# A change to a kernel

A Trainium2 kernel in raw Bass. Each change is traced through the code before it is run; then its result is given, and at the end why.

## The inputs

From the reference program:

~~~python
D_MODEL = 1024
BATCH = 1
SEQ = 512
DEPTH = 2
D_MLSTM = D_MODEL
N_MLSTM_HEADS = 4
MLSTM_HEAD_DIM = D_MLSTM // N_MLSTM_HEADS
D_CONV = D_MODEL
N_CONV_GROUPS = 8
D_MIX = D_MLSTM + D_CONV
D_IN_PROJ = 2 * D_MLSTM + 2 * D_CONV
MLSTM_CONV_K = 4
CONFORMER_CONV_K = 31
CHUNK = 128
D_FF = 4 * D_MODEL
N_ADA = 6
EPS = 1e-6
DEPTH_2 = 1
HEAD_DIM = 64
A_HEADS = 8
A_KV_HEADS = 2
IDX_HEADS = 8
IDX_DIM = 64
TOPK_MAX = 256
B_HEADS = 8
B_KV_HEADS = 2
WINDOW = 128
Q_BLOCK = 128
D_FF_2 = 4 * D_MODEL
ROPE_THETA = 10000.0
RMS_EPS = 1e-6
LN_EPS = 1e-6
A_Q = A_HEADS * HEAD_DIM
A_KV = A_KV_HEADS * HEAD_DIM
IDX_Q = IDX_HEADS * IDX_DIM
B_Q = B_HEADS * HEAD_DIM
B_KV = B_KV_HEADS * HEAD_DIM
SPLIT_SIZES = (A_Q, A_KV, A_KV, IDX_Q, IDX_DIM, IDX_HEADS, B_Q, B_KV, B_KV, D_MODEL, D_MODEL)
D_IN = sum(SPLIT_SIZES)
_drawn_inputs = setup_inputs
def setup_inputs(seed=0):
    out = dict(first_inputs(seed))
    for name, value in second_inputs(seed + 1).items():
        if name != "x":
            out[name + "_2"] = value
    return out
def setup_inputs(seed=0):
    import zlib
    import numpy as np
    out = dict(_drawn_inputs(seed))
    spreads = {}
    factors = {'b_conv_m': 4.332,
     'g_mh': 3.299,
     'b_dw': 3.629,
     'b_cn': 6.398,
     'attn_norm_w_2': 5.682,
     'idx_k_norm_w_2': 8.0,
     'idx_k_norm_b_2': 8.0,
     'sinks_2': 33.28,
     'mlp_norm_w_2': 3.331,
     'final_norm_w_2': 8.011}
    for name, (base, spread) in spreads.items():
        noise = np.random.default_rng([zlib.crc32(name.encode()), seed]).standard_normal(out[name].shape)
        drawn = base * np.exp(spread * noise) if base else spread * noise
        out[name] = __import__('jax').numpy.asarray(drawn.astype(out[name].dtype))
    for name, factor in factors.items():
        out[name] = (out[name] * factor).astype(out[name].dtype)
    return out
~~~

## The kernel

This version passes the check below. Parts that the changes do not touch are left out, as marked.

~~~python
from contextlib import ExitStack
import numpy as np
import concourse.bass as bass
from concourse import mybir
ALU = mybir.AluOpType
ACT = mybir.ActivationFunctionType
F32 = mybir.dt.float32
F32R = mybir.dt.float32r
P = 128
T = 512
D = 1024
NT = D // P
LAYERS = 2
HEADS = 4
BLK = T // P
FF = 4
EPS = 1e-6
DVE_GROUP = 21
NEG = -1e30
# ... lines 20 to 27 stand in the diff
AHEAD = 3
I_GLU, I_XM, I_V, I_Q, I_K, I_GATE, I_Z, I_OUT, I_FF = 0, 16, 24, 26, 28, 30, 32, 40, 56
FF_CHUNKS = 16
LAYER_CHUNKS = I_FF + FF * FF_CHUNKS
GATE_CHUNKS = (I_GATE, I_GATE + 1)
O_GLU, O_XM, O_V, O_Q, O_K, O_VT, O_Z, O_HEAD, O_OUTH, O_FF = 0, 16, 24, 32, 40, 48, 56, 64, 80, 88
FF_TILES = 16
LAYER_TILES = O_FF + FF * FF_TILES
ADA_FIRST, ADA_GLU, ADA_UNITS, ADA_GROUP = 4, 8, 12, 3
V_BADA, V_GPREM, V_GPOSTM, V_GPREF, V_GPOSTF, V_BCM, V_GMH, V_BDW, V_GCN, V_BCN = 0, 48, 56, 64, 72, 80, 88, 96, 104, 112
V_WCM, V_WDW = 128, 160
PARAM_DMAS = 15
class Signal:
    def __init__(self, sem, layer=0, group=0):
        self.sem, self.layer, self.group = sem, layer, group
class Place:
    def __init__(self, layer=0, group=None):
        self.layer, self.group = layer, group
    def value(self, signal, n):
        v = n
        if signal.layer:
            v = self.layer * signal.layer + v
        if signal.group and self.group is not None:
            v = self.group * signal.group + v
# ... lines 52 to 59 left out
    def wait(self, n=None):
        v = self.n if n is None else n
        for register, per in self.loops:
            v = register * per + v
        self.eng.wait_ge(self.sem, v)
# ... lines 65 to 106 left out
def layer_plan():
# ... lines 108 to 111 left out
    for p in range(4):
        plan.pair(O_XM + 2 * p)
# ... lines 114 to 131 left out
SELECTED = float(np.float32(-3e38))
# ... lines 133 to 169 left out
def program(nc, w, out):
    ctx = ExitStack()
    with ctx:
# ... lines 173 to 179 left out
        AROW, XROW = T + CONV_C - 1, T + CONV_M - 1
        SA, SB_, SC, SD = 0, SLOT, 2 * SLOT, 3 * SLOT
        SE = SD + NT * AROW
        SF = SE + NT * XROW
        SG, SH = SF + SLOT, SF + 2 * SLOT
        starts = [SA, SB_, SC, SD, SE, SF, SG, SH, SH + SLOT]
        slots_f, slots_r = [], []
        for k, (start, end) in enumerate(zip(starts, starts[1:])):
            with nc.sbuf_tensor(f"slot{k}_f", [P, end - start], F32) as slot_f:
                slots_f.append(slot_f)
            slots_r.append(sb(f"slot{k}_r", [P, end - start], F32R))
# ... lines 191 to 214 left out
        zero = small[:, 0:1]
# ... lines 216 to 233 left out
        def xm(t, a=0, n=XROW):
# ... lines 235 to 238 left out
        vtok = region_f[:, SF:SF + BLK * D].rearrange("p (s c) -> p s c", s=BLK)
# ... lines 240 to 305 left out
        xmh_ready = Signal(sem("xm_high_ready"), 8)
        xms_ready = Signal(sem("xm_split_ready"), 8)
        c4_ready = Signal(sem("short_conv_ready"), 8)
# ... lines 309 to 345 left out
        cv_ready = Signal(sem("long_conv_ready"), SHARED)
        tap_first = Signal(sem("first_taps_ready"), SHARES)
        tap_ready = Signal(sem("tap_product_ready"), TAPS)
        tap_used = Signal(sem("tap_product_added"), TAPS)
# ... lines 350 to 385 left out
        pt_done = Signal(sem("probs_transposed"))
        pv_done = Signal(sem("attention_product_done"))
        sink_diff = Signal(sem("sink_difference"))
        sink_ready = Signal(sem("sink_exp_ready"))
        ot_done = Signal(sem("output_transposed"))
        ot_high = Signal(sem("output_high"))
        mix_value = Signal(sem("mixed_value"))
        mix_high = Signal(sem("mixed_high"))
        mix_split = Signal(sem("mixed_split"))
        final_ready = Signal(sem("final_norm_ready"))
        rows_done = Signal(sem("result_rows_done"))
        pt_ready = [Signal(sem(f"transposed_probs_ready{e}")) for e in range(2)]
        out_ready = [Signal(sem(f"result_rows_ready{e}")) for e in range(2)]
        act_sem = sem("scalar_steps")
        dve_sem = sem("vector_steps")
        pool_sem = sem("gpsimd_steps")
        stored = sem("stored")
# ... lines 403 to 408 stand in the diff
            return PM[3] if j % 2 else PM[2 if hd else 1]
        def square(m, t):
            return tile(SH if m == 1 else SF, t)
        def wait(eng, place, signal, n):
            eng.wait_ge(signal.sem, place.value(signal, n))
        def settled(eng):
            eng.sem_inc(passed, 1)
        def wait_loaded(eng, place, i):
            wait(eng, place, loaded[chunk_slot(i)], 16 * (i // RING + 1))
        def wait_used(eng, place, plan, i):
            counted = plan.used[i + 1] if i >= 0 else 2 * (i + 1)
            wait(eng, place, done, USED_FIRST + counted)
        def wait_done(eng, place, plan, o):
            wait(eng, place, done, USED_FIRST + plan.tile[o])
        def wait_taken(eng, place, o):
            wait(eng, place, taken[o % 4], o // 4 + 2)
        def wait_bank(eng, place, o):
# ... lines 426 to 430 left out
        def _(sp):
# ... lines 432 to 434 left out
            def load(plan, i, src, dst=None):
# ... lines 436 to 438 left out
                sp.dma_start(slot if dst is None else dst(slot), src).then_inc(loaded[chunk_slot(i)].sem, 16)
# ... lines 440 to 444 left out
            def load_ada(layer, columns, k, slot=SG):
                for b in range(2):
                    wait(sp, place, (ada_used, ada_summed)[b], k + 1)
                    settled(sp)
                    src = w["w_ada"][layer, b * 4 * P:(b + 1) * 4 * P, columns]
                    sp.dma_start(ada_raw(slot, b), rows_of(src)).then_inc(ada_loaded[b].sem, 16)
            def unit_cols(unit):
                return slice(unit * T, (unit + 1) * T)
            def load_group(plan, i0, first, second, g, k_ada=None):
# ... lines 454 to 456 left out
                for p in range(4):
                    load_pair(plan, i0 + 2 * p, lambda r, c: first(r, c), 0, g * D + p * CW)
# ... lines 459 to 469 left out
            for l in range(LAYERS):
# ... lines 471 to 474 left out
                def param(dst, src):
                    sp.dma_start(dst, src).then_inc(params_loaded.sem, 16)
                def load_params():
                    for name, at in vectors:
                        src = w[name][l].rearrange("(t p) -> t p", p=P)
                        param(rows[at:at + src.shape[0], 0, :], src)
# ... lines 481 to 526 left out
            for p, (col, n) in enumerate(PROJ):
# ... lines 528 to 532 left out
                if p == 1:
                    for r, name in enumerate(("attn_norm_w_2", "mlp_norm_w_2", "final_norm_w_2")):
                        src = w[name][0] if r < 2 else w[name]
                        sp.dma_start(rows_2[r * NT:(r + 1) * NT, :],
                                     src.rearrange("(t p) -> t p", p=P)).then_inc(params_2.sem, 16)
# ... lines 538 to 560 left out
        def _(pool):
# ... lines 562 to 577 left out
            for b in range(4):
                pool.sem_inc(taken[b].sem, 1)
            def low_part(place, plan, i):
                if i in plan.plain:
                    return
                n = plan.width.get(i, CW)
                s = chunk_slot(i)
                wait(pool, place, high_ready, plan.split(i))
                pool.tensor_tensor(ring_low[:, s, :, 0:n], ring_f[:, s, :, 0:n], ring_high[:, s, :, 0:n].bitcast(F32),
                                   ALU.subtract).then_inc(low_ready.sem, 1)
            def sum_squares(place, m, chain):
                for t in range(1, NT - 1):
                    wait(pool, place, sq_ready, 8 * m + t + 1)
                    if t > 1:
                        wait(pool, place, sq_sums, (NT - 2) * chain + t - 1)
                    pool.tensor_tensor(square(m, 0), square(m, 0), square(m, t), ALU.add).then_inc(sq_sums.sem, 1)
            class Taps:
                def __init__(self):
# ... lines 596 to 602 stand in the diff
                            wait(pool, place, tap_used, u + 1 - SHARES)
                        wait(pool, place, tap_ready, u + 1)
                        pool.tensor_tensor(tile(SC, t), tile(SC, t), tap[u % 4], ALU.add).then_inc(tap_used.sem, 1)
                    self.added = min(self.added + n, TAPS)
            for l in range(LAYERS):
                place = Place(l)
                taps = Taps()
                for i in range(I_GATE):
# ... lines 611 to 620 stand in the diff
                    pool.tensor_tensor(head_square(2 * hd), head_square(2 * hd), head_square(2 * hd + 1),
                                       ALU.add).then_inc(pair_sums.sem, 1)
                for i in range(I_OUT + AHEAD + HEADS, I_FF):
                    low_part(place, LAYER, i)
                sum_squares(place, 1, 0)
                with pool.Fori(0, FF) as g:
                    for i in range(I_FF, I_FF + FF_CHUNKS):
                        low_part(Place(l, g), LAYER, i)
                sum_squares(place, 3, 1)
            place = Place(LAYERS)
            low_part(place, SECOND, 0)
            pool.memset(mask_pair, 0.0).then_inc(pool_sem, 1)
            pool.wait_ge(pool_sem, 9)
            pool.affine_select(out=mask_own, in_=mask_own, compare_op=ALU.is_ge, fill=NEG, base=0,
                               pattern=[[-1, P]], channel_multiplier=1).then_inc(masks_ready.sem, 1)
            pool.affine_select(out=mask_before, in_=mask_before, compare_op=ALU.is_ge, fill=NEG, base=-1,
                               pattern=[[1, P]], channel_multiplier=-1).then_inc(masks_ready.sem, 1)
# ... lines 638 to 645 left out
        def _(act):
# ... lines 647 to 664 left out
            def square_root_next():
                steps.did(act.activation(idle, zero, ACT.Sqrt))
                steps.wait()
            def deviation(place, sums, n, signal):
                act.activation(root[:, 0:sums.shape[1]], sums, ACT.Sqrt, bias=eps_col,
                               scale=1.0 / n).then_inc(signal.sem, 1)
            def norm_stats(place, m, src, ready):
                for t in range(NT):
                    ready(t)
                    act.activation(square(m, t), src(t), ACT.Square).then_inc(sq_ready.sem, 1)
# ... lines 675 to 677 left out
            def split_high(place, n, move=None):
                for t in range(NT):
                    wait(act, place, hv_ready, 8 * n + t + 1)
                    if move is not None:
                        ins = act.activation(tile_r(SA, t), va[:, t % 2, :], ACT.Identity, bias=move(t))
# ... lines 683 to 685 left out
            def mlp_group(place, plan, ahead, i0, o0, sums=None, last=None):
# ... lines 687 to 693 left out
                        hidden_high(place, o0, t - 1)
                hidden_high(place, o0, NT - 1)
                if sums is None:
                    ahead.of(place, i0 + FF_CHUNKS - 1, last)
                else:
                    m, src = sums
                    def summed(t):
                        ahead.of(place, i0 + NT + t, last)
                        wait_taken(act, place, o0 + NT + t)
                    norm_stats(place, m, src, summed)
            def hidden_high(place, o0, t):
                wait_taken(act, place, o0 + t)
                act.activation(tile_r(SC, t), va[:, t % 2, :], ACT.Copy).then_inc(fh_ready.sem, 1)
            def conv_high(place, t):
                wait(act, place, ca_ready, t + 1)
                act.activation(tile_r(SD, t), tile(SC, t), ACT.Copy).then_inc(cah_ready.sem, 1)
            class Taps:
# ... lines 711 to 723 stand in the diff
                        act.activation(tap[u % 4], gated(t, k, T), ACT.Identity,
                                       scale=cols[:, at:at + 1]).then_inc(tap_ready.sem, 1)
                    self.made = min(self.made + n, TAPS)
            act.wait_ge(consts.sem, 1)
            act.wait_ge(c_cols.sem, 1)
            act.activation(cact[:], PM[0][:, 0:NT], ACT.Silu).then_inc(c_act.sem, 1)
            for i in range(AHEAD):
                high_part(Place(), LAYER, i)
            for l in range(LAYERS):
                place = Place(l)
# ... lines 734 to 764 stand in the diff
                        if 5 + t < NT:
                            silu_short(5 + t)
                        wait_done(act, place, LAYER, o)
                        wait(act, place, xms_ready, t + 1)
                        act.activation(xm(t, CONV_M - 1, T), bank(o)[:], ACT.Copy).then_inc(taken[o % 4].sem, 1)
# ... lines 770 to 782 stand in the diff
                    wait_done(act, place, LAYER, O_K + 2 * hd + 1)
                    for t in (2 * hd, 2 * hd + 1):
                        o = O_K + t
                        act.activation(tile(SG, t), bank(o)[:], ACT.Copy).then_inc(taken[o % 4].sem, 1)
                    taps.make(place, 2)
                for j in range(8):
                    if j == 4:
                        ahead.of(place, I_GATE)
                    wait(act, place, vtr_done, j + 1)
                    o = O_VT + j
                    for half, signal in ((0, vhalf_ready), (1, taken[o % 4])):
                        hd = 2 * (j % 2) + half
# ... lines 795 to 801 stand in the diff
                wait(act, place, fg_done, 1)
                steps.did(act.activation(gu, PM[1][0:HEADS, :], ACT.Abs))
                steps.wait()
                steps.did(act.activation(gu, gu, ACT.Exp, scale=-1.0))
                steps.wait()
                act.activation(gu, gu, ACT.Ln, bias=one_col[0:HEADS]).then_inc(lsig_ready.sem, 1)
                def conv_square(t):
                    wait(act, place, cxc_ready, t + 1)
                    act.activation(tile(SD, t), tile(SC, t), ACT.Square).then_inc(csq_ready.sem, 1)
                for t in range(NT):
                    o = O_Z + t
                    ahead.of(place, I_Z + t)
                    if t == 6:
                        conv_square(6)
                        conv_square(7)
                    wait_done(act, place, LAYER, o)
                    if t == 2:
# ... lines 819 to 821 left out
                    taps.make(place, 4)
# ... lines 823 to 825 left out
                taps.make(place, TAPS)
                def decay(h, j):
# ... lines 828 to 832 left out
                    if j < BLK - 1:
                        steps.did(act.activation(wexp[j][:, P:T - j * P], PM[0][:, (j + 1) * P:T],
                                                 ACT.Exp, bias=a_col))
                        steps.wait()
                    act.activation(wexp[j][:, 0:P], dg[j], ACT.Exp).then_inc(w_ready.sem, 1)
                def floor_wide(h):
                    wait(act, place, tap_used, TAPS)
# ... lines 840 to 857 left out
                for t in range(NT):
                    wait(act, place, cy_ready, t + 1)
                    act.activation(tile(SC, t), tile(SC, t), ACT.Silu, scale=cols[:, V_GCN + t:V_GCN + t + 1],
                                   bias=cols[:, V_BCN + t:V_BCN + t + 1]).then_inc(ca_ready.sem, 1)
# ... lines 862 to 888 left out
                def head_out_high(t):
                    wait(act, place, hy_ready, t + 1)
                    act.activation(tile_r(SF, t), va[:, t % 2, :], ACT.Copy).then_inc(hyh_ready.sem, 1)
# ... lines 892 to 912 left out
            def swap(src, dst, signal, quadrants=4):
                for q in range(quadrants):
                    p0, p1 = q * 32, (q ^ 1) * 32
                    act.activation(dst[p0:p0 + 32, :], src[p1:p1 + 32, :], ACT.Copy).then_inc(signal.sem, 1)
# ... lines 917 to 934 left out
            steps.did(act.activation(ik_rstd, PM[2][0:HD, :], ACT.Ln, bias=eps_col[0:HD], scale=1.0 / HD))
# ... lines 936 to 956 left out
            for t in range(2 * NT):
# ... lines 958 to 960 left out
                act.activation(tile(SF, t), bank(o)[:], ACT.Sigmoid).then_inc(taken[o % 4].sem, 1)
# ... lines 962 to 984 left out
            for u in range(UNITS + 3):
                wd, h = u // 8, u % 8
                if u < UNITS:
                    n = unit_keys(u)
                    act.wait_ge(logit_ready.sem, u + 1)
                    act.activation(LG[u % 4][:, 0:n], LG[u % 4][:, 0:n], ACT.Exp, bias=neg_max(u), scale=-1.0,
# ... lines 991 to 1021 left out
        def _(dve):
            steps = Steps(dve, dve_sem)
            pending = []
            def ada_take():
                while pending:
                    place, k, dst = pending.pop()
                    wait(dve, place, ada_cols, k + 1)
                    settled(dve)
                    steps.did(dve.tensor_copy(dst, PM[1][:, 0:4]))
            def ada_unit(place, k, dst, slot=SG):
                wait(dve, place, ada_summed, k + 1)
                for b in range(2):
                    wait(dve, place, ada_loaded[b], 16 * (k + 1))
                    for kk in range(4):
# ... lines 1036 to 1038 left out
                        if b + kk:
# ... lines 1040 to 1043 left out
                            ins = dve.scalar_tensor_tensor(ada_acc[:] if b and kk == 3 else PM[0][:], ada_raw(slot, b)[:, kk, :],
                                                           c_col, PM[0][:], ALU.mult, ALU.add)
# ... lines 1046 to 1053 left out
                pending.append((place, k, dst))
            def refine(sums, n, count, signal):
                r, y = root[:, 0:count], inv_cols[:, 0:count]
                v, q = sums[:, 2 * P:2 * P + count], sums[:, 3 * P:3 * P + count]
                steps.did(dve.tensor_scalar(v, sums[:, 0:count], 1.0 / n, EPS, ALU.mult, ALU.add))
# ... lines 1059 to 1064 left out
                dve.scalar_tensor_tensor(y, q, 1.5, y, ALU.add, ALU.mult).then_inc(signal.sem, 1)
# ... lines 1066 to 1070 left out
            def normalise(place, m, n, gain, move):
# ... lines 1072 to 1075 left out
                def low(t):
                    wait(dve, place, hh_ready, 8 * n + t + 1)
                    dve.scalar_tensor_tensor(tile_r(SB_, t), va[:, t % 2, :], move(t), tile_r(SA, t).bitcast(F32),
                                             ALU.add, ALU.subtract).then_inc(hs_ready.sem, 1)
# ... lines 1080 to 1086 left out
            def residual(place, m, x0, slot, gain):
                token_rstd(place, m)
                for t in range(0, NT, 2):
# ... lines 1090 to 1093 left out
                    for u in (t, t + 1):
                        steps.wait(steps.n - 1 + u - t)
                        dve.scalar_tensor_tensor(X[:, u, :], PB[u % 4][:], gain(u), X[:, u, :],
                                                 ALU.mult, ALU.add).then_inc(x_ready.sem, 1)
            def mlp_group(place, plan, o0, k0, between=None, dst=lambda t: tile(SE, t)):
                def low(t):
                    wait(dve, place, fh_ready, k0 + t + 1)
                    dve.tensor_tensor(tile_r(SD, t), va[:, t % 2, :], tile_r(SC, t).bitcast(F32),
                                      ALU.subtract).then_inc(fs_ready.sem, 1)
                for t in range(NT):
                    wait(dve, place, relu_ready, k0 + t + 1)
                    if t >= 2:
                        wait(dve, place, fs_ready, k0 + t - 1)
                    dve.scalar_tensor_tensor(va[:, t % 2, :], bank(o0 + t)[:], 0.0, sqt[:, t % 2, :],
                                             ALU.max, ALU.mult).then_inc(taken[(o0 + t) % 4].sem, 1)
                    if t:
                        low(t - 1)
                low(NT - 1)
                for t in range(NT):
                    if between is not None and t % 2 == 0:
                        between(t // 2)
                    o = o0 + NT + t
                    wait_done(dve, place, plan, o)
# ... lines 1117 to 1123 stand in the diff
                    for t in (t0, t0 + 1):
                        wk = cols[:, weight + k * NT + t:weight + k * NT + t + 1]
                        running = PM[2 + t % 2][:]
                        sum_in = tile(dst, t) if k == begin else running
                        sum_out = tile(dst, t) if k == end - 1 else running
                        if k == 0:
                            ins = dve.tensor_scalar(sum_out, src(t, k, T), wk, bias(t), ALU.mult, ALU.add)
                        else:
                            if k > begin:
                                steps.wait(steps.n - 1 if k < taps - 1 or t == t0 else steps.n)
                            ins = dve.scalar_tensor_tensor(sum_out, src(t, k, T), wk, sum_in, ALU.mult, ALU.add)
                        if k < taps - 1:
                            steps.did(ins)
# ... lines 1137 to 1150 stand in the diff
                dve.tensor_copy(X[:, t, :], PB[t % 4][:]).then_inc(x_ready.sem, 1)
            steps.did(dve.tensor_scalar(neg_ident, ident[0:HEADS, 0:HEADS], -1.0, None, ALU.mult))
            dve.wait_ge(c_act.sem, 1)
            for k in range(ADA_FIRST):
                ada_unit(Place(), k, mod[0][:, 4 * k:4 * k + 4])
            ada_take()
            for l in range(LAYERS):
                place = Place(l)
                md = mod[l]
                wait(dve, place, cols_done, 1)
                steps.did(dve.tensor_copy(cols[:, 0:V_BCN + NT], PM[0][:, 0:V_BCN + NT]))
                steps.did(dve.tensor_copy(cols[:, V_WCM:V_WDW + CONV_C * NT], PM[0][:, V_WCM:V_WDW + CONV_C * NT]))
                steps.wait()
                steps.did(dve.tensor_tensor(md[:, 0:16], md[:, 0:16], cols[:, V_BADA:V_BADA + 16], ALU.add))
                steps.wait()
                steps.did(dve.scalar_tensor_tensor(scale[:, 0:NT], md[:, 8:16], 1.0, cols[:, V_GPREM:V_GPREM + NT],
                                                   ALU.add, ALU.mult))
                steps.did(dve.tensor_copy(shift[:, 0:NT], md[:, 0:NT]))
                steps.wait()
                normalise(place, 0, 0, lambda t: scale[:, t:t + 1], lambda t: shift[:, t:t + 1])
                steps.did(dve.memset(region_f[:, SD:SE].rearrange("p (t c) -> p t c", t=NT)[:, :, 0:CONV_C - 1], 0.0))
                steps.did(dve.memset(region_f[:, SE:SF].rearrange("p (t c) -> p t c", t=NT)[:, :, 0:CONV_M - 1], 0.0))
                def modulation(k, slot=SG):
                    if l == 0:
                        ada_unit(place, k, md[:, 4 * k:4 * k + 4], slot)
                def glu(p):
                    for t in (2 * p, 2 * p + 1):
                        o = o_glua(t)
                        wait_taken(dve, place, o_glub(t))
                        wait_done(dve, place, LAYER, o)
                        dve.tensor_tensor(gated(t, CONV_C - 1, T), bank(o)[:], tile(SC, t),
                                          ALU.mult).then_inc(taken[o % 4].sem, 1)
                    for t in (2 * p, 2 * p + 1):
                        wait_taken(dve, place, o_glua(t))
                def xm_low(*tiles):
                    for t in tiles:
                        wait(dve, place, xmh_ready, t + 1)
                        dve.tensor_tensor(tile_r(SH, t), xm(t, CONV_M - 1, T), tile_r(SG, t).bitcast(F32),
                                          ALU.subtract).then_inc(xms_ready.sem, 1)
                def xc_low(*tiles):
                    for t in tiles:
                        wait(dve, place, xch_ready, t + 1)
                        dve.tensor_tensor(tile_r(SF, t), tile(SF, t), tile_r(SG, t).bitcast(F32),
                                          ALU.subtract).then_inc(xcs_ready.sem, 1)
                late = 14 if l == 0 else 24
                modulation(4)
                glu(0)
                modulation(5)
                long_conv(place, 0, 0, 14)
                glu(1)
                modulation(6)
                long_conv(place, 0, 14, 29)
# ... lines 1203 to 1227 stand in the diff
                wait(dve, place, vhalf_ready, 8)
                for j in range(4, 8):
                    wait_taken(dve, place, O_VT + j)
                steps.did(dve.tensor_scalar(v_sums, v_sums, -1.0 / (2 * P), None, ALU.mult))
                steps.wait()
                for s in range(BLK):
                    for hd in range(HEADS):
                        at = s * HEADS + hd
                        v = vtok[:, s, hd * 2 * P:(hd + 1) * 2 * P]
                        dve.tensor_scalar(v, v, v_sums[:, at:at + 1], None, ALU.add).then_inc(vc_ready.sem, 1)
                wait(dve, place, gates_biased, 1)
                wait(dve, place, lsig_ready, 1)
                steps.did(dve.scalar_tensor_tensor(glf, PM[1][0:HEADS, :], 0.0, gu, ALU.min, ALU.subtract))
                steps.wait()
                steps.did(dve.tensor_tensor_scan(gb, one_row, glf, 0.0, ALU.mult, ALU.add))
                steps.wait()
                steps.did(dve.tensor_tensor(a_row, gt[0:HEADS], gb, ALU.subtract))
                steps.wait()
# ... lines 1246 to 1252 stand in the diff
                                             ALU.add).then_inc(cxc_ready.sem, 1)
                def diagonal(h):
                    wait(dve, place, bc_done, h + 1)
                    for j in range(BLK):
                        a_col = a_cols[:, j * HEADS + h:j * HEADS + h + 1]
                        dve.scalar_tensor_tensor(dg[j], PM[0][:, j * P:(j + 1) * P], a_col, upper[:],
                                                 ALU.add, ALU.add).then_inc(dg_ready.sem, 1)
                def weighted(h, j):
                    wait(dve, place, w_ready, 4 * h + j + 1)
                    wait(dve, place, qk_done, 4 * h + j + 1)
                    if h and j == 0:
                        wait(dve, place, head_done, 3 * h)
                    dve.scalar_tensor_tensor(prob[:, j, j * P:T], score_bank(h, j)[:, 0:T - j * P], 1.0 / 16,
                                             wexp[j][:, 0:T - j * P], ALU.mult, ALU.mult).then_inc(p_ready.sem, 1)
                def floored(h):
                    wait(dve, place, head_done, 3 * h + 3)
                    wait(dve, place, floor_ready, h + 1)
# ... lines 1270 to 1338 left out
                def head_low(t):
                    wait(dve, place, hyh_ready, t + 1)
                    dve.tensor_tensor(tile_r(SG, t), va[:, t % 2, :], tile_r(SF, t).bitcast(F32),
# ... lines 1342 to 1349 left out
                for t in range(NT):
# ... lines 1351 to 1355 left out
                    dve.tensor_tensor(tile(SA, t), bank(o)[:], tile(SA, t), ALU.add).then_inc(taken[o % 4].sem, 1)
                ada_take()
                steps.wait()
                steps.did(dve.tensor_tensor(md[:, 16:48], md[:, 16:48], cols[:, V_BADA + 16:V_BADA + 48], ALU.add))
                steps.wait()
                for dst, m, g in ((1, 2, V_GPOSTM), (3, 5, V_GPOSTF)):
                    steps.did(dve.tensor_tensor(scale[:, dst * NT:(dst + 1) * NT], md[:, m * NT:(m + 1) * NT],
                                                cols[:, g:g + NT], ALU.mult))
                steps.did(dve.scalar_tensor_tensor(scale[:, 2 * NT:3 * NT], md[:, 4 * NT:5 * NT], 1.0,
                                                   cols[:, V_GPREF:V_GPREF + NT], ALU.add, ALU.mult))
# ... lines 1366 to 1405 left out
            def rope(r, dst):
# ... lines 1407 to 1415 left out
                for to, p0, p1 in dst:
                    dve.tensor_tensor(to, v[p0:p1, :], s[p0:p1, :], ALU.add).then_inc(roped.sem, 1)
# ... lines 1418 to 1429 left out
            dve.scalar_tensor_tensor(ik_c, PM[1][0:HD, :], -1.0 / HD, ik_raw[0:HD, :], ALU.mult,
                                     ALU.add).then_inc(ik_centred.sem, 1)
# ... lines 1432 to 1436 left out
            dve.tensor_scalar(ik_c, ik_c, idx_gain, idx_move, ALU.mult, ALU.add).then_inc(ik_normed.sem, 1)
# ... lines 1438 to 1441 left out
            for e in range(2):
                dve.tensor_tensor(IKD[e * HD:(e + 1) * HD, :], ik_c, ik_tmp, ALU.add).then_inc(ik_ready.sem, 1)
# ... lines 1444 to 1459 left out
            for u in range(3 * IH):
# ... lines 1461 to 1469 left out
                else:
                    dve.wait_ge(relu_used.sem, u)
                    ins = dve.scalar_tensor_tensor(sc, relu_s[u % 2][:, 0:n], wcol, sc, ALU.mult, ALU.add)
# ... lines 1473 to 1477 left out
                steps.did(dve.tensor_tensor(own, own, mask_own, ALU.add))
# ... lines 1479 to 1481 left out
            def logits(u):
# ... lines 1483 to 1485 left out
                if wd < 4:
                    mask = mask_own if qb == 0 else mask_pair
                    first = neg_sink[:, h:h + 1]
                else:
                    mask = mask_own if qb == 0 else AM[qb][:, 0:n]
                    first = -SELECTED
# ... lines 1492 to 1494 left out
                dve.tensor_tensor_reduce(LG[u % 4][:, 0:n], PM[u % 2][:, 0:n], mask, -1.0 / 8, first,
                                         ALU.add, ALU.min, neg_max(u)).then_inc(logit_ready.sem, 1)
# ... lines 1497 to 1502 left out
            def block_out(wd):
# ... lines 1504 to 1506 left out
                if wd < 4:
                    dve.wait_ge(sink_ready.sem, wd + 1)
                    steps.did(dve.tensor_tensor(sums, sums, sink_exp, ALU.add))
# ... lines 1510 to 1541 left out
            for t in range(NT + 1):
                if t < NT:
# ... lines 1544 to 1548 left out
                    dve.tensor_tensor(va[:, t % 2, :], bank(ya)[:], tile(SF, t), ALU.mult).then_inc(taken[ya % 4].sem, 1)
# ... lines 1550 to 1553 left out
                    dve.tensor_tensor(va[:, t % 2, :], va[:, t % 2, :], sqt[:, t % 2, :], ALU.add).then_inc(mix_value.sem, 1)
# ... lines 1555 to 1558 left out
            for t in range(NT):
                o = U_OUT + t
                wait_done(dve, place, SECOND, o)
                dve.tensor_tensor(X[:, t, :], bank(o)[:], X[:, t, :], ALU.add).then_inc(taken[o % 4].sem, 1)
            normalise_2(1, 1, NT)
            with dve.Fori(0, FF - 1) as g:
                steps.enter(g, 0)
                mlp_group(Place(LAYERS, g), SECOND, U_FF, 0, dst=lambda t: X[:, t, :])
                steps.leave(FF - 1)
            mlp_group(Place(LAYERS, FF - 1), SECOND, U_FF, 0, dst=lambda t: X[:, t, :])
# ... lines 1569 to 1581 left out
        def _(pe):
# ... lines 1583 to 1607 left out
            class Need:
                def __init__(self, waiting):
                    self.waiting, self.seen = waiting, set()
                def __call__(self, k):
                    if k not in self.seen:
                        self.seen.add(k)
# ... lines 1614 to 1619 left out
            def spread(dst, columns):
                for s in range(BLK):
                    ins = pe.matmul(dst[:, s * P:(s + 1) * P], columns[:, s:s + 1].to_broadcast([P, P]), ident[:],
# ... lines 1623 to 1659 left out
            for l in range(LAYERS):
# ... lines 1661 to 1673 left out
                for p in range(4):
                    use_pair(place, LAYER, I_XM + 2 * p, O_XM + 2 * p, (SA, SB_), h)
                for i0, o0, ready, slots in ((I_V, O_V, xms_ready, (SG, SH)), (I_Q, O_Q, xcs_ready, (SG, SF)),
                                             (I_K, O_K, xcs_ready, (SG, SF))):
# ... lines 1678 to 1683 left out
                def value_transposes(j):
# ... lines 1685 to 1688 left out
                    for q in range(4):
                        ins = pe.transpose(bank(O_VT + j)[:, q * P:(q + 1) * P],
                                           xm(4 * (j % 2) + q, CONV_M - 1 + j // 2 * P, P), ident[:])
                    ins.then_inc(vtr_done.sem, 1)
                n = 0
                for i, kinds in ((I_GATE, (0, 1)), (I_GATE + 1, (2,))):
                    wait_loaded(pe, place, i)
                    weights = gate_weights(ring_f[:, chunk_slot(i), :, :], 2 * len(kinds))
                    for a, kind in enumerate(kinds):
                        o0 = (O_Q, O_K, O_V)[kind]
                        for dt in range(2):
                            for hd in range(HEADS):
                                t = 2 * hd + dt
                                wait_taken(pe, place, o0 + t)
                                src = (tile(SH, t), tile(SG, t), xm(t, CONV_M - 1, T))[kind]
                                ins = pe.matmul(PM[0][0:8, :], weights[:, 2 * a + dt, 8 * hd:8 * hd + 8], src,
                                                start=n == 0, stop=n == 3 * NT - 1)
                                n += 1
                                if a == len(kinds) - 1 and dt == 1 and hd == HEADS - 1:
                                    ins.then_inc(done.sem, 1)
                                if n % 3 == 0:
                                    value_transposes(n // 3 - 1)
                wait_used(pe, place, LAYER, I_GATE + 1)
                pe.sem_inc(gates_done.sem, 1)
                z = Need(lambda k: None)
# ... lines 1714 to 1723 stand in the diff
                        wait(pe, place, cxc_ready, t - 1)
                    pe.matmul(PM[t % 2][:], ones[:], tile(SC, t), start=True, stop=True).then_inc(cmean.sem, 1)
                def conv_var(t):
                    if t == 0:
                        wait(pe, place, cv_ready, SHARED)
                    wait(pe, place, csq_ready, t + 1)
                    token_sums(PM[2][:, t * BLK:(t + 1) * BLK], tile(SD, t), True, True).then_inc(cvar.sem, 1)
                gate_product(0)
                wait(pe, place, gates_biased, 1)
                pe.matmul(PM[1][0:P - HEADS, :], ident[0:8, HEADS:P], gt, start=True, stop=True).then_inc(fg_done.sem, 1)
                gate_product(1)
                gate_product(2)
                wait(pe, place, mrow_ready, 1)
                settled(pe)
                for s in range(BLK):
                    for n, row in enumerate((a_row, m_row)):
                        at = (n * BLK + s) * HEADS
# ... lines 1741 to 1871 left out
                for p in range(4):
                    use_half(place, LAYER, I_OUT + 8 + 2 * p, O_OUTH + 2 * p, (SF, SG), 0, y)
                    if l == 0 and p:
                        ada_columns(place, ADA_GLU + p - 1)
                    use_half(place, LAYER, I_OUT + 8 + 2 * p, O_OUTH + 2 * p, (SF, SG), 1, y)
# ... lines 1877 to 2034 left out
~~~

## The check

Each version is built for the chip and then run in the instruction-level simulator with its race detector on. The run must end, and the outputs must be finite and agree with the reference within bounds. A version can fail by a data race, a semaphore race, a deadlock, NaN or inf, wrong values, a read of memory that it has not written, or a refusal by the build. The simulator fills memory that was never written with NaN and refuses most reads of bytes that still belong to an earlier tile.

## Change 1, to the kernel above

~~~diff
--- before.py
+++ after.py
@@ -20,8 +20,9 @@
 CONV_M, CONV_C = 4, 31
 SHARED = 6
 SHARES = NT - SHARED
+TAP_TILE = 2
 TAPS = (CONV_C - 1) * SHARES
-TAPS_FROM = 21
+TAPS_FROM = 11
 RING = 4
 KC = 4
 CW = 256
@@ -403,6 +404,8 @@
         passed = sem("waits_passed")
         def chunk_slot(i):
             return i % RING
+        def conv_count(t):
+            return t + 1 if t < TAP_TILE else t + 1 - SHARES
         def head_square(t):
             return tile(SH, t)
         def score_bank(hd, j):
@@ -596,7 +599,7 @@
                     self.added = 0
                 def add(self, place, n):
                     for u in range(self.added, min(self.added + n, TAPS)):
-                        t = SHARED + u % SHARES
+                        t = TAP_TILE + u % SHARES
                         if u < SHARES:
                             wait(pool, place, tap_first, u + 1)
                         else:
@@ -611,10 +614,10 @@
                     low_part(place, LAYER, i)
                     if i >= TAPS_FROM:
                         taps.add(place, 2)
-                taps.add(place, 26)
+                taps.add(place, 10)
                 for i in range(I_Z, I_OUT + AHEAD):
                     low_part(place, LAYER, i)
-                    taps.add(place, 4)
+                    taps.add(place, 2)
                 for hd in range(HEADS):
                     low_part(place, LAYER, I_OUT + AHEAD + hd)
                     wait(pool, place, sqn_ready, 2 * hd + 2)
@@ -711,13 +714,13 @@
                 def __init__(self):
                     self.made = 0
                 def first(self, place):
-                    for t in range(SHARED, NT):
+                    for t in range(TAP_TILE, TAP_TILE + SHARES):
                         wait_taken(act, place, o_glua(t))
                         act.activation(tile(SC, t), gated(t, 0, T), ACT.Identity, bias=cols[:, V_BDW + t:V_BDW + t + 1],
                                        scale=cols[:, V_WDW + t:V_WDW + t + 1]).then_inc(tap_first.sem, 1)
                 def make(self, place, n):
                     for u in range(self.made, min(self.made + n, TAPS)):
-                        k, t = 1 + u // SHARES, SHARED + u % SHARES
+                        k, t = 1 + u // SHARES, TAP_TILE + u % SHARES
                         if u >= 4:
                             wait(act, place, tap_used, u - 3)
                         at = V_WDW + k * NT + t
@@ -734,31 +737,43 @@
                 ahead = Ahead(LAYER, AHEAD)
                 norm_stats(place, 0, lambda t: X[:, t, :], lambda t: wait(act, place, x_ready, t + 1))
                 split_high(place, 0, lambda t: shift[:, t:t + 1])
+                taps = Taps()
                 for p in range(4):
                     for t in (2 * p, 2 * p + 1):
                         ahead.of(place, I_GLU + 4 * p + t % 2)
+                        if t == 4:
+                            taps.first(place)
+                        if p > 1 and t % 2 == 0:
+                            taps.make(place, 2)
                         wait_done(act, place, LAYER, o_glub(t))
                         act.activation(tile(SC, t), bank(o_glub(t))[:], ACT.Sigmoid).then_inc(taken[o_glub(t) % 4].sem, 1)
+                    if p > 1:
+                        taps.make(place, 2)
                     ahead.of(place, I_GLU + 4 * p + 2)
+                    if p > 1:
+                        taps.make(place, 2)
                     ahead.of(place, I_GLU + 4 * p + 3)
+                    if p > 1:
+                        taps.make(place, 2)
                 def silu_short(t):
                     wait(act, place, c4_ready, t + 1)
                     act.activation(tile(SF, t), tile(SF, t), ACT.Silu,
                                    bias=cols[:, V_BCM + t:V_BCM + t + 1]).then_inc(xc_ready.sem, 1)
-                taps = Taps()
                 wait(act, place, ada_summed, 1 + (ADA_GLU if l == 0 else 2 * ADA_UNITS))
                 for t in range(NT):
                     o = O_XM + t
                     ahead.of(place, I_XM + t)
+                    if t % 2 == 0:
+                        taps.make(place, 2)
                     wait_done(act, place, LAYER, o)
                     act.activation(tile_r(SG, t), bank(o)[:], ACT.Copy).then_inc(xmh_ready.sem, 1)
                     act.activation(xm(t, CONV_M - 1, T), bank(o)[:], ACT.Copy).then_inc(taken[o % 4].sem, 1)
-                    if t == 0:
-                        taps.first(place)
-                    taps.make(place, 1 if t == 3 else 2)
+                    if t % 2:
+                        taps.make(place, 2)
                     if t >= 3:
                         silu_short(t - 3)
                 for hd in range(HEADS):
+                    taps.make(place, 1)
                     for t in (2 * hd, 2 * hd + 1):
                         o = O_V + t
                         ahead.of(place, I_V + hd // 2)
@@ -770,13 +785,12 @@
                     for t in (2 * hd, 2 * hd + 1):
                         wait(act, place, xc_ready, t + 1)
                         act.activation(tile_r(SG, t), tile(SF, t), ACT.Copy).then_inc(xch_ready.sem, 1)
-                    taps.make(place, 1)
                 for t in range(NT):
                     o = O_Q + t
                     ahead.of(place, I_Q + t // 4)
                     wait_done(act, place, LAYER, o)
                     act.activation(tile(SH, t), bank(o)[:], ACT.Copy).then_inc(taken[o % 4].sem, 1)
-                    if t % 4:
+                    if t % 2:
                         taps.make(place, 1)
                 for hd in range(HEADS):
                     ahead.of(place, I_K + hd // 2)
@@ -795,7 +809,7 @@
                         at = j // 2 * HEADS + hd
                         act.activation(vtok[:, j // 2, hd * 2 * P:(hd + 1) * 2 * P], bank(o)[:, half * 2 * P:(half + 1) * 2 * P],
                                        ACT.Copy, accum_out=v_sums[:, at:at + 1]).then_inc(signal.sem, 1)
-                    taps.make(place, 2)
+                    taps.make(place, 1)
                 ahead.of(place, I_GATE + 1)
                 steps.did(act.activation(idle, zero, ACT.Exp))
                 steps.wait()
@@ -1117,7 +1131,7 @@
                     dve.tensor_tensor(dst(t), bank(o)[:], dst(t), ALU.add).then_inc(taken[o % 4].sem, 1)
             def clear_y(place):
                 steps.did(dve.memset(region_f[:, SE:SE + SLOT], 0.0))
-            def conv_pair(place, t0, taps, weight, src, dst, bias, signal, begin=0, end=None):
+            def conv_pair(place, t0, taps, weight, src, dst, bias, signal, counted, begin=0, end=None):
                 end = taps if end is None else end
                 steps.wait()
                 for k in range(begin, end):
@@ -1137,14 +1151,14 @@
                         else:
                             ins.then_inc(signal.sem, 1)
                 if end == taps:
-                    wait(dve, place, signal, t0 + 2)
+                    wait(dve, place, signal, counted)
             def long_conv(place, t0, begin=0, end=CONV_C):
                 conv_pair(place, t0, CONV_C, V_WDW, gated, SC, lambda t: cols[:, V_BDW + t:V_BDW + t + 1], cv_ready,
-                          begin, end)
+                          conv_count(t0 + 1), begin, end)
             def short_conv(place, t0):
                 for t in (t0, t0 + 1):
                     wait_taken(dve, place, O_XM + t)
-                conv_pair(place, t0, CONV_M, V_WCM, xm, SF, lambda t: zero, c4_ready)
+                conv_pair(place, t0, CONV_M, V_WCM, xm, SF, lambda t: zero, c4_ready, t0 + 2)
             dve.wait_ge(consts.sem, 1)
             for t in range(NT):
                 wait(dve, Place(), xt_done, t + 1)
@@ -1203,25 +1217,25 @@
                 glu(2)
                 modulation(7)
                 long_conv(place, 0, 29)
-                long_conv(place, 2, 0, 14)
+                long_conv(place, 4, 0, 14)
                 glu(3)
                 ada_take()
                 if l:
-                    long_conv(place, 2, 14, 20)
+                    long_conv(place, 4, 14, 20)
                 short_conv(place, 0)
                 if l:
-                    long_conv(place, 2, 20, 24)
+                    long_conv(place, 4, 20, 24)
                 short_conv(place, 2)
                 xm_low(0, 1, 2, 3)
                 short_conv(place, 4)
                 xm_low(4, 5)
+                xm_low(6, 7)
                 short_conv(place, 6)
-                xm_low(6, 7)
                 xc_low(0, 1, 2, 3)
-                long_conv(place, 2, late, late + 3)
+                long_conv(place, 4, late, late + 3)
                 xc_low(4, 5, 6, 7)
-                long_conv(place, 2, late + 3)
-                long_conv(place, 4, 0, 12 if l == 0 else 22)
+                long_conv(place, 4, late + 3)
+                long_conv(place, 6, 0, 12 if l == 0 else 22)
                 wait(dve, place, gates_done, 1)
                 wait(dve, place, vtr_done, 8)
                 dve.tensor_scalar(gt, PM[0][0:8, :], bgate, None, ALU.add).then_inc(gates_biased.sem, 1)
@@ -1246,7 +1260,7 @@
                 steps.did(dve.tensor_tensor_scan(max_row, a_row, a_row, 0.0, ALU.max, ALU.max))
                 steps.wait()
                 dve.tensor_tensor(m_row, gb, max_row, ALU.add).then_inc(mrow_ready.sem, 1)
-                long_conv(place, 4, 12 if l == 0 else 22)
+                long_conv(place, 6, 12 if l == 0 else 22)
                 for t in range(NT):
                     wait(dve, place, cmean, t + 1)
                     dve.scalar_tensor_tensor(tile(SC, t), PM[t % 2][:], -1.0 / P, tile(SC, t), ALU.mult,
@@ -1714,10 +1728,10 @@
                 def gate_product(c):
                     use_half(place, LAYER, I_Z + c // 2 * 2, O_Z + c // 2 * 2, (SA, SB_), c % 2, z)
                 def conv_mean(t):
-                    if t < SHARED:
-                        wait(pe, place, cv_ready, t + 1)
+                    if TAP_TILE <= t < TAP_TILE + SHARES:
+                        wait(pe, place, tap_used, TAPS - SHARES + t - TAP_TILE + 1)
                     else:
-                        wait(pe, place, tap_used, TAPS - SHARES + t - SHARED + 1)
+                        wait(pe, place, cv_ready, conv_count(t))
                     if t < 2:
                         wait(pe, place, acol_ready, 1)
                     else:
~~~

### Trace

1. Hunks in order.
 - Constants: `TAP_TILE = 2` is new and `TAPS_FROM` goes from 21 to 11. `TAPS` = 30 * 2 = 60.
 - `conv_count(t)`: the `cv_ready` count for each tile.
 - Pool `Taps.add`: works on `tile(SC, 2..3)` instead of 6..7. The numbers added per chunk change (2 from chunk 11, then 10, then 2 per Z chunk).
 - ScalarE `Taps.first`/`make`: tiles 2 and 3, reading `gated(2..3)`.
 - ScalarE GLU loop: `first` before sigmoid 4, with makes inside p = 2, 3. Makes are also redistributed in XM, V, Q and VT.
 - `conv_pair`: a `counted` argument replaces `t0 + 2`.
 - VectorE order: long convolutions now cover 0, 4, 6, and `xm_low(6, 7)` moves ahead of `short_conv(6)`.
 - TensorE `conv_mean`: tiles 2 and 3 wait on `tap_used`, the others on `cv_ready`.

2. Counts of `cv_ready`. VectorE signals tiles 0, 1, 4, 5, 6, 7 as 1 to 6. `conv_count` gives 1, 2 for tiles 0, 1 and t - 1 for the rest: 3, 4, 5, 6. `long_conv(place, 6, ...)` waits for 6, which is `SHARED`. For tile 2 `conv_mean` waits for 60 - 2 + 0 + 1 = 59, and for tile 3, 60. Pool's u = 58 and 59 are the last additions to tiles 2 and 3. All agree. Positional arguments of `conv_pair` also match: `signal, counted, begin, end`.

3. Is SC free for the early first tap? `first` waits `wait_taken(act, place, o_glua(t))` for t = 2, 3. VectorE raises that on the multiply that reads `tile(SC, t)` and writes `gated(t)`. So both the sigmoid's reader and the gated writer are covered. The left pad comes from a VectorE memset. `glu(1)` runs after `long_conv(place, 0, 0, 14)`, whose `steps.wait()` covers the memset, so the pad is ordered too. This closes.

4. Can ScalarE block on `glu(1)` for ever? By then `ahead.of(8)` with AHEAD 3 has covered chunk 11. Pair p = 1 needs chunks 4..7, and sigmoids 2 and 3 are issued. The printed lines show no dependence of `glu(1)` on sigmoid 4. TensorE's `ada_columns` placement in this phase is left out, so nothing is claimed there beyond this.

5. Tap ring of four: `make` number N needs `tap_used` N - 4. Pool after chunk i has added 2(i - 10).
 - p = 2: made 2, 4, 6, 8. The last needs 4 used, hence chunk 12, whose high part came with `ahead.of(9)`.
 - p = 3: made 10, 12, 14, 16. The last needs 12 used, chunk 16, whose high part came with `ahead.of(13)`.
 - XM tile t ends at 18 + 2t made. That needs 14 + 2t used, chunk 17 + t, while the high parts reach 19 + t.
 - In the other direction, XM tile t needs low part 17 + 2(t // 2), behind at most 12 + 2t additions. ScalarE has made at least 16 + 2t.

6. Later counts. V ends at 36, Q at 40, K at 48 and VT at 56.
 - Pool reaches 38 after chunk 29, then 48 through `taps.add(place, 10)`.
 - VT j = 4 makes 53 and needs 49 used: chunk 32, whose high part came with `ahead.of(29)`.
 - VT j = 7 makes 56 and needs 52: chunk 33, from `ahead.of(I_GATE)`.
 - Z t = 0 makes 60 and needs 56: chunk 35, from `ahead.of(32)`.
 - Pool finishes 60 at chunk 37, whose high part comes at Z t = 2.
 No cycle appears in these counts. The storage behind `tap[...]` is declared in left-out lines, so whether it overlaps another buffer during the GLU phase cannot be read.

7. Long convolution pieces. Layer 0: tile pair 4 runs 0..14, then 14..17 and 17..31, since `late` = 14. Layer 1: 0..14, 14..20, 20..24, then 24..27, 27..31. Pair 6 runs 0..12 and 12..31, or 0..22 and 22..31. Every tap occurs once. SC 6 and 7 are first written after `glu(3)` has read them.

8. The moved `xm_low(6, 7)`. Per XM tile ScalarE issues:
 `act.activation(tile_r(SG, t), bank(o)[:], ACT.Copy).then_inc(xmh_ready.sem, 1)`
 `act.activation(xm(t, CONV_M - 1, T), bank(o)[:], ACT.Copy).then_inc(taken[o % 4].sem, 1)`
 `xm_low` waits only `wait(dve, place, xmh_ready, t + 1)`, yet it reads both `tile_r(SG, t)` and `xm(t, CONV_M - 1, T)`. The second read is of bytes written by the instruction after the one signalled. What orders it?

9. Before the change `short_conv(place, 6)` came first. It holds `wait_taken(dve, place, O_XM + t)` for t = 6, 7, the completion of the `xm` copies. For tiles 0..3 `short_conv(0)` and `short_conv(2)` still precede `xm_low(0, 1, 2, 3)`, and `short_conv(4)` precedes `xm_low(4, 5)`. For 6 and 7 the preceding waits now stop at tile 5.
 - Tile 6: `xmh_ready` = 7 says nothing of the copy of `xm(6)`, which comes after that increment on ScalarE's queue.
 - Tile 7: `xmh_ready` = 8 likewise says nothing of the copy of `xm(7)`. O_XM + 7 = 23 is on `taken[3]`. The latest wait on that semaphore was for O_XM + 3 = 19 in `short_conv(2)`, value 19 // 4 + 2 = 6. Tile 23 needs 7.

10. Could another wait on VectorE cover it? `short_conv(4)` waits `taken[0]` and `taken[1]` for tiles 20 and 21, then its own steps and `c4_ready`, which VectorE raises itself. `xm_low(4, 5)` waits `xmh_ready` 5 and 6. None follows the `xm(6)` or `xm(7)` copy. Both engines touch the same SE-region bytes, one writing and one reading, with no semaphore between them. The Trainium skill's architecture page ("The Big Picture") says engines run in parallel and are ordered only through semaphores. VectorE may happen to arrive late, but that is timing and not an order. The suspicion stands.

11. The reverse hazard of the same move: V overwrites `xm(t)` after `xms_ready` t + 1, which for tiles 6 and 7 no longer implies that `short_conv(6)` has read them. `silu_short(5 + t)` for t = 0..2 waits `c4_ready` up to 8, before V tiles 6 and 7. That closes it.

12. Weighing. Counts, tap ring and tile ownership agree on the printed lines. The fault is the read of `xm(6)` and `xm(7)` in `xm_low(6, 7)`, unordered with ScalarE's copy in each layer. A detector that looks for ordering should report it in layer 0, long before any output. If actual timing happened to decide, the values would probably be right, which is the residual chance of a pass. The forecast is a data race.

Verdict before the run: it fails with a data race (chance of passing: 6 in 100).

### Result

The version failed with a data race.

~~~text
RaceCondition: Single-core race (core 0)
READ(slot4_f) without proper synchronization with prior op WRITE(slot4_f) which is Activation instruction #102, but this READ is only synchronized with Activation instructions through #101.
Prior Instruction I-2424 : ACT Activation out=[dt.float32@slot4_f_set+3093:[[4120, 128], [1, 512]]] in=[dt.float32@product2_set:[[512, 128], [1, 512]], 0, 1, 0] func=ActivationFunctionType.Copy  update:S[product_taken2]++1
Current Instruction I-5346 : DVE TensorTensor wait:S[xm_high_ready]>=7 out=[dt.float32r@slot7_r_set+3072:[[4096, 128], [1, 512]]] in=[dt.float32@slot4_f_set+3093:[[4120, 128], [1, 512]], dt.float32@slot6_r_set+3072:[[4096, 128], [1, 512]]] op=AluOpType.subtract  update:S[xm_split_ready]++1
~~~

## Trying a fix

Steps 8 to 10 found this: `slot4_f` is the `xm` region, I-2424 the `xm(6)` copy, and I-5346 waits only `xm_high_ready` 7. `xm_low` needs that copy's `taken` count. Waiting there, for every tile, keeps the move and also cures tile 7.

~~~diff
--- before.py
+++ after.py
@@ -1200,4 +1200,5 @@
                     for t in tiles:
                         wait(dve, place, xmh_ready, t + 1)
+                        wait_taken(dve, place, O_XM + t)
                         dve.tensor_tensor(tile_r(SH, t), xm(t, CONV_M - 1, T), tile_r(SG, t).bitcast(F32),
                                           ALU.subtract).then_inc(xms_ready.sem, 1)
~~~

Tiles 6 and 7 wait for 7 on `taken[2]` and `taken[3]`, raised by the `xm` copies themselves. `short_conv(6)` already used both waits, and ScalarE reaches those copies needing only `c4_ready` up to 4, so no cycle appears. Tiles 0 to 5 repeat waits already passed. The remaining risk is a fault hidden later, in the unprinted tap storage or the second layer; the printed counts favour a pass. Chance of passing: 85 in 100.

The patched version passed the check.

The pass confirms that the added wait cures the fault; the patched version was not run on a chip. It keeps the move. The copies for tiles 6 and 7 now hold back their low parts, and the waits for tiles 0 to 5 repeat passed ones. By the printed code, the wait at 6 and 7 alone would do; that was not run. The forecast's "needing only `c4_ready` up to 4" is false: ScalarE also passes `wait_done` and, in `taps.make`, `tap_used`.

## Why change 1 failed

The deciding rule, from the Trainium skill's "The Big Picture", is that engines run in parallel and synchronize only through semaphores. A count raised by one instruction does not cover the next one on the same queue. Before the change, `short_conv(place, 6)` supplied the missing wait. A chip is exposed too: a VectorE read that comes early takes old bytes into the low part. Whether timing would hide it there is not run.

The trace in hindsight. The forecast was right. Steps 8 to 10 decided it: the signal precedes the copy, the moved call lost its protection, and no other wait covers it. Recounted, 19 // 4 + 2 = 6 and 23 // 4 + 2 = 7 hold. So do the tap counts 32, 36, 40, 48, 56 and 60, and Pool's 38 and 48.

Step 4 left TensorE's `ada_columns` placement open, and steps 5 and 6 leaned on left-out `Ahead` code and the unseen storage behind `tap`. The patched version keeps all of that and passes, so for the simulator those doubts are settled. The message names tile 6; tile 7 has the same fault by the code, but no run showed it separately.

To carry over. When a call on one engine is moved ahead of another, list the waits the overtaken call performed and check, for each operand that the moved call reads or writes, that a wait it still follows counts an increment raised by the other engine's last conflicting access, or by something ordered after that access has completed. An increment raised by an earlier instruction does not cover it.
